# A change to a kernel

A Trainium2 kernel in raw Bass. Each change is traced through the code before it is run; then its result is given, and at the end why.

## The inputs

From the reference program:

~~~python
D_MODEL = 2048
BATCH = 1
SEQ = 256
DEPTH = 2
N_A_LAYERS = DEPTH // 2
N_B_LAYERS = DEPTH - N_A_LAYERS
SSM_EXPAND = 2
D_INNER = SSM_EXPAND * D_MODEL
SSM_HEADDIM = 64
N_SSM_HEADS = D_INNER // SSM_HEADDIM
N_SSM_GROUPS = 8
HEADS_PER_GROUP = N_SSM_HEADS // N_SSM_GROUPS
D_STATE = 128
CONV_W = 4
SSD_CHUNK = 128
GN = N_SSM_GROUPS * D_STATE
CONV_DIM = D_INNER + 2 * GN
D_IN_PROJ = D_INNER + CONV_DIM + N_SSM_HEADS
HEAD_DIM = 64
N_Q_HEADS = D_MODEL // HEAD_DIM
N_KV_HEADS = 8
Q_PER_KV = N_Q_HEADS // N_KV_HEADS
WINDOW = 128
KV_WIDTH = N_KV_HEADS * HEAD_DIM
ROPE_THETA = 10000.0
ATTN_SCALE = 1.0 / math.sqrt(HEAD_DIM)
D_FF = 4 * D_MODEL
DEEPNORM_ALPHA = (2.0 * DEPTH) ** 0.25
DEEPNORM_BETA = (8.0 * DEPTH) ** -0.25
LN_EPS = 1e-5
RMS_EPS = 1e-5
kernel_name = 'yoco_ssd_swa_sink_hybrid'
_drawn_inputs = setup_inputs
def setup_inputs(seed: int = 0) -> dict:
    key = jax.random.key(seed)
    ks = jax.random.split(key, 20)
    f32 = jnp.float32
    nrm = lambda k, shape, scale: jax.random.normal(k, shape, f32) * scale
    x = jax.random.normal(ks[0], (BATCH, SEQ, D_MODEL), f32)
    a_w_in = nrm(ks[1], (N_A_LAYERS, D_MODEL, D_IN_PROJ), D_MODEL ** -0.5)
    a_conv_w = nrm(ks[2], (N_A_LAYERS, CONV_W, CONV_DIM), CONV_W ** -0.5)
    a_conv_b = nrm(ks[3], (N_A_LAYERS, CONV_DIM), 0.02)
    dt0 = jnp.exp(jax.random.uniform(ks[4], (N_A_LAYERS, N_SSM_HEADS), f32,
                                     math.log(1e-3), math.log(1e-1)))
    a_dt_bias = dt0 + jnp.log(-jnp.expm1(-dt0))
    a_A_log = jnp.log(jax.random.uniform(ks[5], (N_A_LAYERS, N_SSM_HEADS), f32, 1.0, 16.0))
    a_D = 1.0 + nrm(ks[6], (N_A_LAYERS, N_SSM_HEADS), 0.1)
    a_norm_w = 1.0 + nrm(ks[7], (N_A_LAYERS, D_INNER), 0.02)
    a_w_out = nrm(ks[8], (N_A_LAYERS, D_INNER, D_MODEL), DEEPNORM_BETA * D_INNER ** -0.5)
    kv_w = jnp.concatenate([
        nrm(ks[9], (D_MODEL, KV_WIDTH), D_MODEL ** -0.5),
        nrm(ks[10], (D_MODEL, KV_WIDTH), DEEPNORM_BETA * D_MODEL ** -0.5)], axis=1)
    b_w_q = nrm(ks[11], (N_B_LAYERS, D_MODEL, N_Q_HEADS * HEAD_DIM), D_MODEL ** -0.5)
    b_sinks = nrm(ks[12], (N_B_LAYERS, N_Q_HEADS), 0.5)
    b_w_o = nrm(ks[13], (N_B_LAYERS, N_Q_HEADS * HEAD_DIM, D_MODEL),
                DEEPNORM_BETA * (N_Q_HEADS * HEAD_DIM) ** -0.5)
    mlp_w1 = nrm(ks[14], (DEPTH, D_MODEL, D_FF), DEEPNORM_BETA * D_MODEL ** -0.5)
    mlp_w2 = nrm(ks[15], (DEPTH, D_FF, D_MODEL), DEEPNORM_BETA * D_FF ** -0.5)
    ln_g = 1.0 + nrm(ks[16], (DEPTH, 2, D_MODEL), 0.02)
    ln_b = nrm(ks[17], (DEPTH, 2, D_MODEL), 0.02)
    return {'x': x, 'a_w_in': a_w_in, 'a_conv_w': a_conv_w, 'a_conv_b': a_conv_b,
            'a_dt_bias': a_dt_bias, 'a_A_log': a_A_log, 'a_D': a_D, 'a_norm_w': a_norm_w,
            'a_w_out': a_w_out, 'kv_w': kv_w, 'b_w_q': b_w_q, 'b_sinks': b_sinks,
            'b_w_o': b_w_o, 'mlp_w1': mlp_w1, 'mlp_w2': mlp_w2, 'ln_g': ln_g, 'ln_b': ln_b}
def setup_inputs(seed=0):
    import zlib
    import numpy as np
    out = dict(_drawn_inputs(seed))
    spreads = {}
    factors = {'a_conv_b': 6.149, 'a_norm_w': 23.728, 'b_sinks': 29.712}
    for name, (base, spread) in spreads.items():
        noise = np.random.default_rng([zlib.crc32(name.encode()), seed]).standard_normal(out[name].shape)
        drawn = base * np.exp(spread * noise) if base else spread * noise
        out[name] = __import__('jax').numpy.asarray(drawn.astype(out[name].dtype))
    for name, factor in factors.items():
        out[name] = (out[name] * factor).astype(out[name].dtype)
    return out
~~~

## The kernel

This version passes the check below. Parts that the changes do not touch are left out, as marked.

~~~python
from collections import defaultdict
from contextlib import contextmanager
import numpy as np
import concourse.bass as bass
from concourse import mybir
F32 = mybir.dt.float32
F32R = mybir.dt.float32r
ACT = mybir.ActivationFunctionType
ALU = mybir.AluOpType
AX = mybir.AxisListType
P = 128
T = 256
NH = T // P
D = 2048
KT = D // P
DI = 4096
NG = 8
GH = 8
HD = 64
GW = GH * HD
DS = 128
NHD = NG * GH
# ... lines 23 to 26 left out
BLK = 512
# ... lines 28 to 30 left out
NEG = -1.0e30
COL_Z, COL_XS, COL_B, COL_C, COL_DT = 0, DI, 2 * DI, 2 * DI + NG * DS, 2 * DI + 2 * NG * DS
CH = 1024
RAW = 4
RING = 8
# ... lines 36 to 42 stand in the diff
        self.eng, self.by_dma = eng, by_dma
        self.n = defaultdict(int)
        self.base = defaultdict(int)
    def step(self, sem):
        return 16 if sem in self.by_dma else 1
    def up(self, sem):
        self.n[sem] += 1
        return self.step(sem)
    def now(self, sem, back=0):
        return (self.base[sem] + (self.n[sem] - back)) * self.step(sem)
    def next(self, sem, k=1):
        self.n[sem] += k
        return self.now(sem)
# ... lines 56 to 58 left out
    def loop(self, times, before, times_of):
        start = dict(self.n)
        per = {sem: times_of * (n - before.get(sem, 0)) for sem, n in start.items()}
        with self.eng.Fori(0, times) as i:
            for sem, k in per.items():
                if k:
                    self.base[sem] = i * k
            yield i
        for sem, n in self.n.items():
            assert n - start.get(sem, 0) == per.get(sem, 0), (sem, n - start.get(sem, 0), per.get(sem, 0))
        for sem, k in per.items():
            self.base[sem] = 0
            self.n[sem] = start[sem] + k * times
def build(nc, t, out):
# ... lines 73 to 78 left out
    cross_out = nc.alloc_semaphore("cross_out")
    dve_step = nc.alloc_semaphore("dve_step")
    pool_step = nc.alloc_semaphore("pool_step")
    selection_ready = nc.alloc_semaphore("selection_ready")
    heads_selected = nc.alloc_semaphore("heads_selected")
    nab_ready = nc.alloc_semaphore("nab_ready")
    uexp_ready = nc.alloc_semaphore("uexp_ready")
# ... lines 86 to 91 stand in the diff
    z_tanh_done = nc.alloc_semaphore("z_tanh_done")
    xdt_ready = nc.alloc_semaphore("xdt_ready")
    m_ready = nc.alloc_semaphore("m_ready")
    y_ready = nc.alloc_semaphore("y_ready")
    y_squared = nc.alloc_semaphore("y_squared")
# ... lines 97 to 111 left out
    full = [nc.alloc_semaphore(f"full{b}") for b in range(8)]
    free = [nc.alloc_semaphore(f"free{b}") for b in range(8)]
# ... lines 114 to 125 left out
    at = [(nc.sbuf_base + 31) // 32 * 32]
    def place(name, shape, dt=F32, offset=None):
        size = int(np.prod(shape[1:])) * 4
        if offset is None:
            offset = at[0]
            at[0] += (size + 31) // 32 * 32
        return nc.alloc_sbuf_tensor_at(name, shape, dt, offset=offset)
    raw = place("raw", [P, RAW, CH])
    whi = place("whi", [P, RING, CH], F32R)
    wlo = place("wlo", [P, RING, CH], F32R)
    actA = place("actA", [P, KT, 2, T], F32R)
    y_at = at[0]
    actB = place("actB", [P, KT, 2, T], F32R)
    yT = place("yT", [P, DI // P, T], F32, y_at)
    res_at = at[0]
# ... lines 141 to 153 stand in the diff
    lng = place("lng", [P, 4, KT])
    lnb = place("lnb", [P, 4, KT])
    dt = place("dt", [P, NH, NHD])
    te = place("te", [P, NHD])
    ecs = place("ecs", [P, NHD])
    Dsk = place("Dsk", [P, NHD])
    cosb = place("cosb", [P, NH, 32])
    sinb = place("sinb", [P, NH, 32])
    sink = place("sink", [P, 32])
    small = place("small", [P, 112])
    scr = (at[0] + 31) // 32 * 32
    space = nc.sbuf_usable_end - scr
    def region(start, limit):
        pos = [start]
        def put(name, shape, dtype=F32):
            x = place(name, shape, dtype, pos[0])
            pos[0] += (int(np.prod(shape[1:])) * 4 + 31) // 32 * 32
            assert pos[0] <= limit, (name, pos[0] - limit)
            return x
        return put
    end = nc.sbuf_usable_end
    put = region(res_at, res_at + NH * D * 4)
    em = put("em", [P, NH, GH * P])
    xdt = put("xdt", [P, NH, GW])
    xD = put("xD", [P, NH, GW])
    xin = place("xin", [P, NH, D], F32, res_at)
# ... lines 180 to 186 stand in the diff
    zs = put("zs", [P, NH, GW])
    xde = put("xde", [P, GW])
    bcb = put("bcb", [P, 3, P])
    st = put("st", [P, GW])
    put = region(y_at, y_at + KT * 2 * T * 4)
    kst = put("kst", [P, K_END])
# ... lines 193 to 195 left out
    dtb = put("dtb", [P, NHD])
    alg = put("alg", [P, NHD])
    eA = put("eA", [P, NHD])
# ... lines 199 to 205 stand in the diff
    gb = place("gb", [P, 2, D], F32, scr)
    put = region(scr + 2 * D * 4, end)
    mcross = put("mcross", [P, 2, T])
    fb = put("fb", [P, 2, T])
    fsq = put("fsq", [P, 2, T])
    hf = put("hf", [P, 2, BLK])
    put = region(scr + 2 * D * 4, end)
    ropeA = put("ropeA", [P, BLK])
    ropeB = put("ropeB", [P, BLK])
# ... lines 215 to 225 stand in the diff
    mvb = small[:, 10:14].rearrange("p (c k) -> p c k", c=2)
    bst = small[:, 16:64].rearrange("p (c k) -> p c k", c=2)
    mx, mm_, nm, sb_, es, rs, den, rinv = [small[:, 64 + 4 * i:68 + 4 * i] for i in range(8)]
    def column_chunk(w, r, c, n=BLK):
        rows = CH // n * P
        return w[bass.ds(r, rows), bass.ds(c, n)].rearrange("(k p) n -> p k n", p=P)
    def group_chunks(g, first=False):
        cols = [COL_B + g * DS, COL_C + g * DS] + [COL_XS + g * GW + i * P for i in range(4)]
        if first:
            cols.insert(2, COL_DT - NHD)
# ... lines 236 to 250 left out
    with block:
        @block.sync
        def _(e):
# ... lines 254 to 284 left out
            before = dict(C.n)
# ... lines 286 to 292 left out
            def mlp(layer):
                before = dict(C.n)
# ... lines 295 to 314 left out
        def _(e):
# ... lines 316 to 326 left out
            def row_tile(b, act, ready={}, inside={}):
# ... lines 328 to 330 left out
                for h in range(2):
                    s = chunk()
                    for k in range(8):
# ... lines 334 to 341 left out
                        last = e.matmul(ps[:, b, T:2 * T], wlo[:, s, w], act[:, kt, 0, :],
                                        start=False, stop=(kt == KT - 1))
                    last.then_inc(w_used, C.up(w_used))
            def column_chunk_products(b0, act, c, ready=0):
# ... lines 346 to 348 left out
                for k in range(2):
                    kt = 2 * c + k
                    w = slice(k * BLK, (k + 1) * BLK)
                    for h in range(NH):
# ... lines 353 to 355 left out
                        last = e.matmul(ps[:, b0 + h, :], act[:, kt, 1, tk], whi[:, s, w], start=False,
# ... lines 357 to 368 left out
            def column_block_by_halves(b0, act, ready=((), ()), after=((), ())):
                slots = []
                for h in range(NH):
                    fill(b0 + h)
                    tk = slice(h * P, (h + 1) * P)
                    for c in range(8):
# ... lines 375 to 378 left out
                        for k in range(2):
# ... lines 380 to 384 left out
                            last = e.matmul(ps[:, b0 + h, :], act[:, kt, 1, tk], hi_w, start=False, stop=(kt == KT - 1))
# ... lines 386 to 396 left out
            def transposes(b, tiles, counted=True):
                fill(b, counted)
                for i, x in enumerate(tiles):
                    last = e.transpose(ps[:, b, i * P:(i + 1) * P], x, ident[:, :])
                last.then_inc(full[b], C.up(full[b]))
# ... lines 402 to 406 left out
            def vector_transposes():
                e.wait_ge(vectors_in, C.next(vectors_in, 6))
                fill(6)
                for k in range(5):
                    last = e.transpose(ps[:, 6, k * 48:(k + 1) * 48], vst[0:48, k, :], ident[0:48, 0:48])
                last = e.transpose(ps[:, 6, 240:272], nst[0:32, :], ident[0:32, 0:32])
                last.then_inc(full[6], C.up(full[6]))
                fill(7)
                for k in range(2):
                    last = e.transpose(ps[:, 7, k * 64:(k + 1) * 64], gst[0:64, k, :], ident[0:64, 0:64])
                last.then_inc(full[7], C.up(full[7]))
# ... lines 418 to 423 left out
            def dt_sums():
# ... lines 425 to 427 left out
                for c in range(NH):
                    last = e.matmul(ps[:, 4, c * NHD:(c + 1) * NHD], kst[:, K_TRI:K_TRI + P],
                                    dv[:, 11, c * NHD:(c + 1) * NHD], start=True, stop=True)
                last.then_inc(full[4], C.up(full[4]))
                fill(5)
                e.matmul(ps[:, 5, 0:NHD], kst[:, K_STRI:K_STRI + P], dv[:, 11, 0:NHD],
# ... lines 434 to 440 stand in the diff
                    transposes(4 + c, [xT[:, par, 2 + i, c * P:(c + 1) * P] for i in range(4)])
                fill(6)
                e.transpose(ps[:, 6, 0:P], xT[:, par, 0, 0:P], ident[:, :])
                for c in range(NH):
                    tk = slice(c * P, (c + 1) * P)
                    last = e.matmul(ps[:, 6, (1 + c) * P:(2 + c) * P], xT[:, par, 0, tk], xT[:, par, 1, tk],
                                    start=True, stop=True)
# ... lines 448 to 465 stand in the diff
                e.wait_ge(m_ready, C.next(m_ready))
                fill(b)
                for h in range(GH):
                    last = e.matmul(ps[:, b, h * HD:(h + 1) * HD], em[:, c, h * P:(h + 1) * P],
                                    xdt[:, c, h * HD:(h + 1) * HD], start=True, stop=True)
                last.then_inc(full[b], C.up(full[b]))
            def s4():
                e.wait_ge(xdt_ready, C.next(xdt_ready))
                fill(4)
                e.matmul(ps[:, 4, :], bcb[:, 0, :], xde[:, :], start=True, stop=True).then_inc(full[4], C.up(full[4]))
                intra(0, 5)
            def s5(par):
# ... lines 478 to 480 left out
                e.matmul(ps[:, 6, :], xT[:, par, 1, P:T], st[:, :], start=True, stop=True).then_inc(
# ... lines 482 to 510 left out
            before = dict(C.n)
# ... lines 512 to 529 left out
            def mlp(by_halves):
# ... lines 531 to 533 left out
                before = dict(C.n)
# ... lines 535 to 551 left out
            def scores(b, c, j):
                kv = 2 * b + j
                if c == 0:
# ... lines 555 to 557 left out
                    for i in range(4):
                        last = e.matmul(ps[:, 4, i * P:(i + 1) * P], qT[:, i, 0:P], kz[:, kv, 0:P],
# ... lines 560 to 562 left out
                for half in range(2):
# ... lines 564 to 567 left out
                    for i in range(2):
                        last = e.matmul(ps[:, 4 + half, i * T:(i + 1) * T], qT[:, 2 * half + i, P:T], kz[:, kv, :],
# ... lines 570 to 579 left out
            def values(b, c, j):
# ... lines 581 to 584 left out
                for i in range(4):
                    for kc in range(1 + c):
                        last = e.matmul(ps[:, 6, i * HD:(i + 1) * HD], pT[:, (1 + c) * i + kc, :],
# ... lines 588 to 619 left out
            for b in range(QB):
                b0 = 2 * ((b + 1) % 2)
# ... lines 622 to 638 left out
        def _(e):
            C = Counts(e, by_dma)
            C.n[w_used] = -1
            def split_weights():
                i = C.n[w_hi_done]
                if i < TOTAL:
                    s, r = i % RING, i % RAW
                    e.wait_ge(loaded[r], C.next(loaded[r]))
                    e.activation(whi[:, s, :], raw[:, r, :], ACT.Copy).then_inc(w_hi_done, C.up(w_hi_done))
# ... lines 648 to 652 left out
            def products():
                e.wait_ge(w_used, C.now(w_used))
            def hi(dst, src):
                e.activation(dst, src, ACT.Copy).then_inc(act_hi_done, C.up(act_hi_done))
# ... lines 657 to 664 left out
            x_hi(1)
            split_weights()
            x_hi(2)
            x_hi(3)
            for _ in range(LEAD - 1):
                split_weights()
            C.n[full[6]] += 1
            C.n[full[7]] += 1
# ... lines 673 to 681 stand in the diff
            def dt_cross():
                products()
                e.activation(dth[:, 0, :], ps[:, 4, T:2 * T], ACT.Copy).then_inc(cross_out, C.up(cross_out))
            def dt_exp():
                C.n[full[5]] += 1
                e.wait_ge(nab_ready, C.next(nab_ready))
                e.activation(dv[:, 2, :], dv[:, 1, :], ACT.Exp).then_inc(uexp_ready, C.up(uexp_ready))
            def dt_decays():
                e.wait_ge(cs_ready, C.next(cs_ready))
                e.activation(ecs[:, :], dv[:, 9, NHD:2 * NHD], ACT.Exp)
                e.wait_ge(full[5], C.next(full[5]))
# ... lines 693 to 704 stand in the diff
            def z_tanh():
                products()
                for c in range(NH):
# ... lines 708 to 720 stand in the diff
                C.n[full[4]] += 1
            def square(c):
                e.wait_ge(y_ready, C.next(y_ready))
                e.activation(em[:, c, 0:GW], yb[:, c, :], ACT.Square, accum_out=ss[:, c:c + 1]).then_inc(
                    y_squared, C.up(y_squared))
                if c:
                    C.n[full[6]] += 1
                    C.n[full[7]] += 1
            def scale_y():
                e.wait_ge(rstd_ready, C.next(rstd_ready))
                for c in range(NH):
                    e.activation(xdt[:, c, :], yb[:, c, :], ACT.Copy, scale=rstd[:, c:c + 1]).then_inc(
                        y_normed, C.up(y_normed))
            def first_group():
# ... lines 735 to 737 left out
                cross(0)
# ... lines 739 to 811 left out
            before = dict(C.n)
# ... lines 813 to 843 left out
            def affine(l, h, g, buf):
# ... lines 845 to 847 left out
                for i in range(4):
                    kt = 4 * g + i
                    last = e.activation(buf[:, 1, i * P:(i + 1) * P], ps[:, bank, i * P:(i + 1) * P], ACT.Identity,
                                        bias=lnb[:, l, kt:kt + 1], scale=lng[:, l, kt:kt + 1])
                last.then_inc(act_affine, C.up(act_affine))
# ... lines 853 to 860 left out
            def norm(l, buf, taken=6):
# ... lines 862 to 865 left out
                for h in range(NH):
# ... lines 867 to 873 left out
                    affine(l, h, 2, buf)
                    affine_of_dve(h, 3, buf)
# ... lines 876 to 881 left out
                hi(actB[:, i, 0, :], fsq[:, i % 2, :])
            def mlp_slab(taken=0):
# ... lines 884 to 896 stand in the diff
                before = dict(C.n)
                mlp_slab()
                with C.loop(2, before, 1):
                    mlp_slab()
                mlp_slab(taken)
            for b, k in FULLS[0].items():
# ... lines 903 to 907 left out
            def kz_out():
                for h in range(NH):
                    e.wait_ge(full[6 + h], C.next(full[6 + h]))
                    for j in range(2):
                        rows = slice(j * HD, (j + 1) * HD)
                        last = e.activation(kz[rows, :, h * P:(h + 1) * P].rearrange("p (t j) n -> p t j n", j=2)[:, :, j, :],
                                            tiles(6 + h)[rows, :, :], ACT.Copy)
                    last.then_inc(free[6 + h], C.up(free[6 + h]))
            def qT_out():
                for h in range(NH):
                    e.wait_ge(full[6 + h], C.next(full[6 + h]))
                    e.activation(qT[:, :, h * P:(h + 1) * P], tiles(6 + h), ACT.Copy).then_inc(
                        free[6 + h], C.up(free[6 + h]))
            def exps(c):
# ... lines 922 to 932 left out
                e.activation(es[:, :], sb_[:, :], ACT.Exp).then_inc(exps_ready, C.up(exps_ready))
# ... lines 934 to 975 left out
        def _(e):
            C = Counts(e, by_dma)
            C.n[w_used] = -1
            def split_weights():
                i = C.n[w_split]
                if i < TOTAL:
                    s, r = i % RING, i % RAW
                    e.wait_ge(w_hi_done, C.next(w_hi_done))
                    e.tensor_tensor(wlo[:, s, :], raw[:, r, :], whi[:, s, :].bitcast(F32), ALU.subtract).then_inc(
# ... lines 985 to 988 left out
            def products():
                e.wait_ge(w_used, C.now(w_used))
            def lo(dst, src, hi_part, done=act_split):
                e.wait_ge(act_hi_done, C.next(act_hi_done))
                e.tensor_tensor(dst, src, hi_part.bitcast(F32), ALU.subtract).then_inc(done, C.up(done))
            def tiles(b):
                return ps[:, b, :].rearrange("p (t n) -> p t n", n=P)
            def heads(x, n=GH):
                return x.rearrange("p (h d) -> p h d", h=n)
            def per_head(x, g):
                return x[:, bass.ds(g * GH, GH)].unsqueeze(2).broadcast_to([P, GH, HD])
            def x_lo(g):
                for h in range(NH):
                    b = 2 + (2 * g + h) % 6
                    e.wait_ge(full[b], C.next(full[b]))
# ... lines 1004 to 1009 stand in the diff
            x_lo(2)
            x_lo(3)
            for _ in range(LEAD - 1):
                split_weights()
            def vectors_out():
                e.wait_ge(full[6], C.next(full[6]))
                cwv = cw[:, :].rearrange("p (g s k) -> p g s k", g=NG, s=6)
# ... lines 1017 to 1032 left out
            def dt_add():
                e.wait_ge(cross_out, C.next(cross_out))
                e.tensor_tensor(dth[:, 1, :], ps[:, 4, 0:T], dth[:, 0, :], ALU.add).then_inc(free[4], C.up(free[4]))
                e.wait_ge(free[4], C.now(free[4]))
                e.memset(small[:, 95:96], 0.0).then_inc(dt_summed, C.up(dt_summed))
            v, nab, u, den_, rec, s_, s2_, q_, lp, cs, dA = [dv[:, i, :] for i in (0, 1, 2, 3, 4, 5, 6, 7, 8, 9, 11)]
            def softplus():
                e.wait_ge(per_head_in, C.next(per_head_in, 3))
                e.wait_ge(full[5], C.next(full[5]))
                e.tensor_tensor(v.rearrange("p (c h) -> p c h", c=NH),
                                ps[:, 5, 0:2 * P].rearrange("p (c n) -> p c n", c=NH)[:, :, NHD:2 * NHD],
                                dtb[:, :].unsqueeze(1).broadcast_to([P, NH, NHD]), ALU.add).then_inc(
                                    free[5], C.up(free[5]))
                e.wait_ge(free[5], C.now(free[5]))
                e.scalar_tensor_tensor(nab, v, -1.0, v, ALU.mult, ALU.min).then_inc(nab_ready, C.up(nab_ready))
                e.wait_ge(uexp_ready, C.next(uexp_ready))
                e.tensor_scalar(den_, u, 2.0, None, ALU.add).then_inc(dve_step, C.up(dve_step))
# ... lines 1050 to 1052 left out
                e.tensor_tensor(s_, u, rec, ALU.mult).then_inc(dve_step, C.up(dve_step))
                e.wait_ge(dve_step, C.now(dve_step))
                e.tensor_tensor(s2_, s_, s_, ALU.mult).then_inc(dve_step, C.up(dve_step))
                e.wait_ge(dve_step, C.now(dve_step))
                e.tensor_scalar(q_, s2_, 1.0 / 15, None, ALU.mult).then_inc(dve_step, C.up(dve_step))
                e.wait_ge(dve_step, C.now(dve_step))
                for k in (13, 11, 9, 7, 5, 3):
                    e.scalar_tensor_tensor(q_, q_, 1.0 / k, s2_, ALU.add, ALU.mult).then_inc(dve_step, C.up(dve_step))
                    e.wait_ge(dve_step, C.now(dve_step))
                e.scalar_tensor_tensor(lp, q_, 1.0, s_, ALU.add, ALU.mult).then_inc(dve_step, C.up(dve_step))
                e.wait_ge(dve_step, C.now(dve_step))
                e.tensor_scalar(lp, lp, 2.0, None, ALU.mult).then_inc(dve_step, C.up(dve_step))
                e.wait_ge(dve_step, C.now(dve_step))
                dtf = dt[:, :, :].rearrange("p c h -> p (c h)")
                e.scalar_tensor_tensor(dtf, v, 0.0, lp, ALU.max, ALU.add).then_inc(dve_step, C.up(dve_step))
                e.wait_ge(dve_step, C.now(dve_step))
                e.scalar_tensor_tensor(
                    dv[:, 11, :].rearrange("p (c h) -> p c h", c=NH), dt[:, :, :], -1.0,
                    eA[:, :].unsqueeze(1).broadcast_to([P, NH, NHD]), ALU.mult, ALU.mult).then_inc(dt_ready, C.up(dt_ready))
            def dt_sums():
                e.wait_ge(full[4], C.next(full[4]))
                e.tensor_copy(cs, ps[:, 4, 0:2 * NHD]).then_inc(free[4], C.up(free[4]))
# ... lines 1075 to 1083 stand in the diff
                C.n[full[6]] += 1
            def conv(i, par):
# ... lines 1086 to 1092 stand in the diff
                    dve_step, C.up(dve_step))
                e.wait_ge(dve_step, C.now(dve_step))
                for k in (2, 1):
                    e.scalar_tensor_tensor(xh[:, x, :], xpad[:, x, k:k + T], w[k], xh[:, x, :], ALU.mult, ALU.add).then_inc(
                        dve_step, C.up(dve_step))
                    e.wait_ge(dve_step, C.now(dve_step))
                e.scalar_tensor_tensor(xh[:, x, :], xpad[:, x, 0:T], w[0], xh[:, x, :], ALU.mult, ALU.add).then_inc(
                    conv_done, C.up(conv_done))
            def silu(i, par):
                e.wait_ge(tanh_done, C.next(tanh_done))
                e.scalar_tensor_tensor(xT[:, par, i, :], thb[:, i % 2, :], 1.0, xh[:, i % 2, :],
                                                  ALU.add, ALU.mult).then_inc(xT_ready, C.up(xT_ready))
            def z_out():
                for c in range(NH):
                    e.wait_ge(z_tanh_done, C.next(z_tanh_done))
                    e.scalar_tensor_tensor(zs[:, c, :], yb[:, c, :], 1.0, ps[:, 2 + c, :],
                                                                ALU.add, ALU.mult).then_inc(
                                                                    free[2 + c], C.up(free[2 + c]))
            def d1(c, g):
                e.wait_ge(full[4 + c], C.next(full[4 + c]))
                e.tensor_tensor(heads(xdt[:, c, :]), heads(ps[:, 4 + c, :]), per_head(dt[:, c, :], g),
                                                 ALU.mult).then_inc(dve_step, C.up(dve_step))
                e.tensor_tensor(heads(xD[:, c, :]), heads(ps[:, 4 + c, :]), per_head(Dsk, g),
                                                     ALU.mult).then_inc(free[4 + c], C.up(free[4 + c]))
                if c:
# ... lines 1118 to 1128 stand in the diff
            def gate(c):
                e.scalar_tensor_tensor(yb[:, c, :], yb[:, c, :], 0.5, zs[:, c, :], ALU.mult, ALU.mult).then_inc(
                    y_ready, C.up(y_ready))
            def d4():
                e.wait_ge(full[5], C.next(full[5]))
                e.tensor_tensor(yb[:, 0, :], ps[:, 5, :], xD[:, 0, :], ALU.add).then_inc(free[5], C.up(free[5]))
# ... lines 1135 to 1138 left out
            def d5(g):
                e.wait_ge(full[6], C.next(full[6]))
                e.tensor_tensor(heads(xde[:, :]), heads(ps[:, 6, :]), per_head(ecs, g), ALU.mult).then_inc(
                    free[6], C.up(free[6]))
                e.wait_ge(free[6], C.now(free[6]))
                e.tensor_tensor(xde[:, :], xde[:, :], xD[:, 1, :], ALU.add).then_inc(dve_step, C.up(dve_step))
                e.wait_ge(dve_step, C.now(dve_step))
                e.wait_ge(full[7], C.next(full[7]))
                e.tensor_tensor(yb[:, 1, :], ps[:, 7, :], xde[:, :], ALU.add).then_inc(free[7], C.up(free[7]))
                e.wait_ge(free[7], C.now(free[7]))
                gate(1)
            def d8(c, g):
                e.wait_ge(full[4 + c], C.next(full[4 + c]))
                e.tensor_tensor(
                    yT[:, bass.ds(4 * g, 4), c * P:(c + 1) * P], tiles(4 + c),
                    nw[:, bass.ds(4 * g, 4)].unsqueeze(2).broadcast_to([P, 4, P]), ALU.mult).then_inc(
# ... lines 1155 to 1192 left out
            def group(g, par):
                step()
                e.tensor_copy(cwg[:, par, :], cw[:, bass.ds(g * 30, 30)]).then_inc(dve_step, C.up(dve_step))
# ... lines 1196 to 1198 left out
                z_out()
                step()
                conv(0, par)
# ... lines 1202 to 1207 stand in the diff
                conv(1, par)
                step()
# ... lines 1210 to 1234 left out
            before = dict(C.n)
# ... lines 1236 to 1251 left out
            def add(nb, h, first=False):
# ... lines 1253 to 1259 left out
            def block_stats(nb, h):
                b = 2 * (nb % 2) + h
                e.wait_ge(free[b], C.now(free[b]))
                e.bn_stats(bst[:, h, nb * 6:(nb + 1) * 6], res[:, h, nb * BLK:(nb + 1) * BLK]).then_inc(
# ... lines 1264 to 1268 left out
            g7 = NG - 1
            step()
# ... lines 1271 to 1276 stand in the diff
            d23(0)
            step()
# ... lines 1279 to 1307 left out
            def affine(l, h, g, buf):
                e.wait_ge(full[4 + g], C.next(full[4 + g]))
                e.wait_ge(act_split, C.now(act_split))
                for i in range(4):
                    kt = 4 * g + i
                    last = e.tensor_scalar(buf[:, 0, i * P:(i + 1) * P], ps[:, 4 + g, i * P:(i + 1) * P],
# ... lines 1314 to 1412 left out
            def mlp():
                before = dict(C.n)
# ... lines 1415 to 1544 left out
            assert all(C.n[full[b]] == k for b, k in FULLS[2].items()), {b: C.n[full[b]] for b in FULLS[2]}
            norm(2, hf)
            mlp()
            last_norm()
# ... lines 1549 to 1557 stand in the diff
                e.tensor_tensor(var, var, epsilon, ALU.add).then_inc(pool_step, C.up(pool_step))
                e.wait_ge(pool_step, C.now(pool_step))
                e.tensor_tensor(rstd, var, mhalf, ALU.pow).then_inc(rstd_ready, C.up(rstd_ready))
            def norm_rstd():
                for h in range(NH):
                    e.wait_ge(mean_var_ready, C.next(mean_var_ready))
                    e.tensor_tensor(var[:, h:h + 1], mvb[:, h, 1:2], epsilon[:, h:h + 1], ALU.add).then_inc(
                        pool_step, C.up(pool_step))
                    e.wait_ge(pool_step, C.now(pool_step))
                    e.tensor_tensor(rstd[:, h:h + 1], var[:, h:h + 1], mhalf[:, h:h + 1], ALU.pow).then_inc(
                        rstd_ready, C.up(rstd_ready))
            for dst, src in ((vst[0:48, 0:4, :], t["conv_w"][0].rearrange("k (t p) -> t k p", p=P)),
# ... lines 1570 to 1573 left out
                             (sink[:, :], t["sinks"].broadcast_to([P, 32]))):
                e.dma_start(dst, src).then_inc(vectors_in, C.up(vectors_in))
            for dst, src in ((dtb, t["dt_bias"]), (alg, t["A_log"]), (Dsk, t["Dskip"])):
                e.dma_start(dst[:, :], src.broadcast_to([P, NHD])).then_inc(per_head_in, C.up(per_head_in))
# ... lines 1578 to 1597 stand in the diff
            def gains(l):
                for i, src in enumerate((t["ln_g"], t["ln_b"])):
                    e.dma_start(gb[:, i, :], src[l // 2, l % 2:l % 2 + 1, :].broadcast_to([P, D])).then_inc(
                        gains_in, C.up(gains_in))
            norm_rstd()
            e.wait_ge(w_used, C.next(w_used, 2 + NG * GROUP_CHUNKS + 2 * SLAB_CHUNKS))
# ... lines 1604 to 1608 left out
            e.wait_ge(res_ready, C.next(res_ready))
            gains(2)
            norm_rstd()
# ... lines 1612 to 1618 stand in the diff
    c = np.zeros((P, K_END), np.float32)
# ... lines 1620 to 1629 stand in the diff
        c[:, K_COS + 32 * h:K_COS + 32 * h + 32] = np.cos(ang[h * P:(h + 1) * P])
        c[:, K_SIN + 32 * h:K_SIN + 32 * h + 32] = np.sin(ang[h * P:(h + 1) * P])
# ... lines 1632 to 1654 left out
~~~

## The check

Each version is built for the chip and then run in the instruction-level simulator with its race detector on. The run must end, and the outputs must be finite and agree with the reference within bounds. A version can fail by a data race, a semaphore race, a deadlock, NaN or inf, wrong values, a read of memory that it has not written, or a refusal by the build. The simulator fills memory that was never written with NaN and refuses most reads of bytes that still belong to an earlier tile.

## Change 1, to the kernel above

~~~diff
--- before.py
+++ after.py
@@ -36,7 +36,7 @@
 LEAD = 6
 GROUP_CHUNKS = 20
 SLAB_CHUNKS = 32
-K_ID, K_TRI, K_STRI, K_SMASK, K_AMASK, K_SEL, K_COS, K_SIN, K_END = 0, 128, 256, 384, 512, 768, 832, 896, 960
+K_ID, K_TRI, K_STRI, K_AMASK, K_SEL, K_COS, K_SIN, K_END = 0, 128, 256, 384, 640, 672, 736, 800
 OUTPUT_PIECES = [(h, slice(c, c + BLK)) for h in range(NH) for c in range(0, D, BLK)]
 class Counts:
     def __init__(self, eng, by_dma):
@@ -86,6 +86,8 @@
     dt_ready = nc.alloc_semaphore("dt_ready")
     cs_ready = nc.alloc_semaphore("cs_ready")
     cs_split = nc.alloc_semaphore("cs_split")
+    cs_turned = nc.alloc_semaphore("cs_turned")
+    decayed = nc.alloc_semaphore("decayed")
     conv_done = nc.alloc_semaphore("conv_done")
     tanh_done = nc.alloc_semaphore("tanh_done")
     xT_ready = nc.alloc_semaphore("xT_ready")
@@ -141,13 +143,13 @@
     res = place("res", [P, NH, D])
     ident = place("ident", [P, P])
     ident_r = place("ident_r", [P, P], F32R)
-    smask_r = place("smask_r", [P, P], F32R)
+    tri = place("tri", [P, P])
     amask_r = place("amask_r", [P, 2, P], F32R)
-    cs2 = place("cs2", [P, NH, P], F32R)
-    ncs2 = place("ncs2", [P, NH, P], F32R)
-    sel2 = place("sel2", [P, NHD])
+    csx = place("csx", [P, NH, 2, P], F32R)
+    css = place("css", [P, NH, 2, P], F32R)
+    selg = place("selg", [P, 4 * GH])
     sel_at = at[0]
-    sel8 = place("sel8", [P, GH, P], F32R)
+    csm = place("csm", [P, GH, P], F32R)
     cw = place("cw", [P, NG * 6 * 5])
     cwg = place("cwg", [P, 2, 30])
     nw = place("nw", [P, DI // P])
@@ -180,7 +182,6 @@
     put = region(scr, end)
     xT = put("xT", [P, 2, 6, T])
     xpad = put("xpad", [P, 2, 3 + T + 1])
-    crossb = put("crossb", [P, 2, T])
     xh = put("xh", [P, 2, T])
     thb = put("thb", [P, 2, T])
     yb = put("yb", [P, NH, GW])
@@ -199,7 +200,7 @@
     dv = put("dv", [P, 12, NH * NHD])
     dth = place("dth", [P, 2, T], F32, y_at + 16 * 1024)
     csr = place("csr", [P, NH, NHD], F32R, y_at + 24 * 1024)
-    cshl = place("cshl", [P, NH, 2, NHD], F32, y_at + 25 * 1024)
+    csrc = place("csrc", [P, 2, NH, NG, 4, GH], F32, y_at + 25 * 1024)
     assert y_at + 16 * 1024 > y_at + 4 * (K_END + 5 * P + P + 2 * P + 3 * NHD + 12 * P)
     act1 = place("act1", [P, KT, 2, T], F32R, scr)
     hf_early = place("hf_early", [P, 2, BLK], F32, y_at)
@@ -215,11 +216,11 @@
     qtok = put("qtok", [P, NH, BLK])
     kz = put("kz", [P, KV, T])
     vtok = place("vtok", [P, NH, BLK], F32, sel_at)
-    otok = put("otok", [P, BLK])
     put = region(scr, scr + 2 * D * 4)
     pb = put("pb", [P, 4, T])
     pT = put("pT", [P, 8, P])
     qT = put("qT", [P, 4, T])
+    otok = put("otok", [P, BLK])
     ps = nc.alloc_psum_tensor("ps", [P, 8, BLK], F32)
     ss, var, rstd = small[:, 0:2], small[:, 2:4], small[:, 4:6]
     mhalf, per_gw, epsilon = [small[:, k:k + 2] for k in (8, 96, 98)]
@@ -434,7 +435,9 @@
                                        start=True, stop=True).then_inc(full[5], C.up(full[5]))
             def cs_transposes():
                 e.wait_ge(cs_split, C.next(cs_split))
-                transposes(6, [cshl[:, c, :, :].rearrange("p a n -> p (a n)") for c in range(NH)])
+                for k in range(2):
+                    transposes(6 + k, [csrc[:, k, c, 4 * i:4 * i + 4, :, :].rearrange("p g a n -> p (g a n)")
+                                       for c in range(NH) for i in range(2)])
             def s1(par):
                 e.wait_ge(xT_ready, C.now(xT_ready))
                 for c in range(NH):
@@ -448,18 +451,14 @@
                 last.then_inc(full[6], C.up(full[6]))
             def seg(c, hh, b):
                 fill(b)
-                o = ps[:, b, :].rearrange("p (h n) -> p h n", h=4)
-                e.matmul(o, ident_r[:, :], smask_r[:, :].unsqueeze(1).broadcast_to([P, 4, P]), start=True, stop=False)
-                e.matmul(o, ncs2[:, c, :], sel8[:, 4 * hh:4 * hh + 4, :], start=False, stop=False)
-                for h in range(4):
-                    last = e.matmul(ps[:, b, h * P:(h + 1) * P], sel8[:, 4 * hh + h, :], cs2[:, c, :],
-                                    start=False, stop=(h == 3))
-                last.then_inc(full[b], C.up(full[b]))
+                e.matmul(ps[:, b, :].rearrange("p (h n) -> p h n", h=4), css[:, c, 0, :], csm[:, 4 * hh:4 * hh + 4, :],
+                         start=True, stop=True).then_inc(full[b], C.up(full[b]))
             def s2():
                 e.wait_ge(heads_selected, C.next(heads_selected))
                 seg(0, 0, 7)
                 seg(0, 1, 6)
             def s3():
+                e.wait_ge(heads_selected, C.next(heads_selected))
                 seg(1, 0, 7)
                 seg(1, 1, 6)
             def intra(c, b):
@@ -673,9 +672,9 @@
             def constants_out():
                 e.wait_ge(consts_in, C.next(consts_in))
                 e.activation(ident_r[:, :], ident[:, :], ACT.Copy)
-                e.activation(smask_r[:, :], kst[:, K_SMASK:K_SMASK + P], ACT.Copy)
+                e.activation(tri[:, :], kst[:, K_TRI:K_TRI + P], ACT.Copy)
                 e.activation(amask_r[:, :, :].rearrange("p a n -> p (a n)"), kst[:, K_AMASK:K_AMASK + 2 * P], ACT.Copy)
-                e.activation(sel2[:, :], kst[:, K_SEL:K_SEL + NHD], ACT.Copy).then_inc(
+                e.activation(selg[:, :], kst[:, K_SEL:K_SEL + 4 * GH], ACT.Copy).then_inc(
                     selection_ready, C.up(selection_ready))
                 e.wait_ge(per_head_in, C.next(per_head_in, 3))
                 e.activation(eA[:, :], alg[:, :], ACT.Exp)
@@ -693,12 +692,22 @@
                 e.activation(te[:, :], ps[:, 5, 0:NHD], ACT.Exp).then_inc(free[5], C.up(free[5]))
             def dt_cs2():
                 e.wait_ge(full[6], C.next(full[6]))
-                e.activation(cs2[:, :, :].rearrange("p c n -> p (c n)"), ps[:, 6, 0:T], ACT.Copy)
-                e.activation(ncs2[:, :, :].rearrange("p c n -> p (c n)"), ps[:, 6, 0:T], ACT.Copy,
-                                           scale=-1.0).then_inc(free[6], C.up(free[6]))
-            def cross(i, b0=0, buf=crossb):
+                e.activation(csx[:, :, :, :].rearrange("p c t n -> p (c t n)"), ps[:, 6, :], ACT.Copy).then_inc(
+                    free[6], C.up(free[6]))
+                e.wait_ge(full[7], C.next(full[7]))
+                e.activation(css[:, :, :, :].rearrange("p c t n -> p (c t n)"), ps[:, 7, :], ACT.Copy).then_inc(
+                    free[7], C.up(free[7]))
+                e.wait_ge(free[6], C.now(free[6]))
+                e.wait_ge(free[7], C.now(free[7]))
+                e.activation(var, ident[:, 0:2], ACT.Copy, scale=0.0).then_inc(cs_turned, C.up(cs_turned))
+            def cross(i):
                 products()
-                e.activation(buf[:, i % 2, :], ps[:, b0 + i % 2, T:2 * T], ACT.Copy).then_inc(cross_out, C.up(cross_out))
+                e.activation(xpad[:, i % 2, 3:3 + T], ps[:, i % 2, T:2 * T], ACT.Copy).then_inc(
+                    cross_out, C.up(cross_out))
+            def mlp_cross(i):
+                products()
+                e.activation(mcross[:, i % 2, :], ps[:, 4 + i % 2, T:2 * T], ACT.Copy).then_inc(
+                    cross_out, C.up(cross_out))
             def tanh(i):
                 e.wait_ge(conv_done, C.next(conv_done))
                 e.activation(thb[:, i % 2, :], xh[:, i % 2, :], ACT.Tanh).then_inc(tanh_done, C.up(tanh_done))
@@ -708,13 +717,15 @@
                     e.activation(yb[:, c, :], ps[:, 2 + c, :], ACT.Tanh, scale=0.5).then_inc(
                         z_tanh_done, C.up(z_tanh_done))
             def a1():
-                e.wait_ge(full[6], C.next(full[6]))
-                e.activation(bcb[:, :, :].rearrange("p a n -> p (a n)"), ps[:, 6, 0:3 * P], ACT.Copy).then_inc(
-                    free[6], C.up(free[6]))
+                C.n[full[6]] += 1
             def decay(c):
                 for hh, b in ((0, 7), (1, 6)):
                     e.wait_ge(full[b], C.next(full[b]))
-                    e.activation(em[:, c, hh * BLK:(hh + 1) * BLK], ps[:, b, :], ACT.Exp).then_inc(free[b], C.up(free[b]))
+                    e.activation(em[:, c, hh * BLK:(hh + 1) * BLK], ps[:, b, :], ACT.Relu, scale=-1.0).then_inc(
+                        free[b], C.up(free[b]))
+                for b in (7, 6):
+                    e.wait_ge(free[b], C.now(free[b]))
+                e.activation(em[:, c, :], em[:, c, :], ACT.Exp, scale=-1.0).then_inc(decayed, C.up(decayed))
             def a4():
                 e.wait_ge(full[4], C.next(full[4], 2))
                 e.activation(st[:, :], ps[:, 4, :], ACT.Copy).then_inc(free[4], C.up(free[4]))
@@ -884,13 +895,13 @@
                 for i in range(SLAB_CHUNKS):
                     step()
                     if i and i % 2 == 0:
-                        cross(i // 2 - 1, 4, mcross)
+                        mlp_cross(i // 2 - 1)
                     if i > 1 and i % 2:
                         f_hi(i // 2 - 1)
                 for i in range(SLAB_CHUNKS - taken):
                     step()
                     if i == 0:
-                        cross(15, 4, mcross)
+                        mlp_cross(15)
                     if i == 1:
                         f_hi(15)
             def mlp(taken=0):
@@ -1004,6 +1015,7 @@
                     tk = slice(h * P, (h + 1) * P)
                     lo(actA[:, 4 * g:4 * g + 4, 1, tk], tiles(b), actA[:, 4 * g:4 * g + 4, 0, tk])
             e.memset(xpad[:, :, 0:3], 0.0)
+            e.memset(csrc[:, :, :, :, :, :].rearrange("p k c g a n -> p (k c g a n)"), 1.0)
             x_lo(0)
             x_lo(1)
             split_weights()
@@ -1075,9 +1087,14 @@
                 e.wait_ge(free[4], C.now(free[4]))
                 e.tensor_copy(csr[:, :, :], cs.rearrange("p (c h) -> p c h", c=NH)).then_inc(cs_ready, C.up(cs_ready))
                 e.wait_ge(cs_ready, C.now(cs_ready))
-                e.tensor_copy(cshl[:, :, 0, :], csr[:, :, :].bitcast(F32))
-                e.tensor_tensor(cshl[:, :, 1, :], cs.rearrange("p (c h) -> p c h", c=NH),
-                                             csr[:, :, :].bitcast(F32), ALU.subtract).then_inc(cs_split, C.up(cs_split))
+                hi_cs = csr[:, :, :].bitcast(F32).rearrange("p c (g n) -> p c g n", n=GH)
+                all_cs = cs.rearrange("p (c g n) -> p c g n", c=NH, n=GH)
+                e.tensor_copy(csrc[:, 0, :, :, 0, :], hi_cs)
+                e.tensor_tensor(csrc[:, 0, :, :, 1, :], all_cs, hi_cs, ALU.subtract)
+                e.tensor_scalar(csrc[:, 1, :, :, 2, :], hi_cs, -1.0, None, ALU.mult)
+                e.tensor_tensor(csrc[:, 1, :, :, 3, :], hi_cs, all_cs, ALU.subtract).then_inc(cs_split, C.up(cs_split))
+                C.n[free[7]] += 1
+                C.n[full[7]] += 1
                 C.n[free[5]] += 1
                 C.n[full[5]] += 1
                 C.n[free[6]] += 1
@@ -1086,7 +1103,7 @@
                 x = i % 2
                 w = [cwg[:, par, i * 5 + k:i * 5 + k + 1] for k in range(5)]
                 e.wait_ge(cross_out, C.next(cross_out))
-                e.tensor_tensor(xpad[:, x, 3:3 + T], ps[:, x, 0:T], crossb[:, x, :], ALU.add).then_inc(
+                e.tensor_tensor(xpad[:, x, 3:3 + T], ps[:, x, 0:T], xpad[:, x, 3:3 + T], ALU.add).then_inc(
                     free[x], C.up(free[x]))
                 e.wait_ge(free[x], C.now(free[x]))
                 e.tensor_scalar(xh[:, x, :], xpad[:, x, 3:3 + T], w[3], w[4], ALU.mult, ALU.add).then_inc(
@@ -1118,11 +1135,17 @@
                     e.wait_ge(dve_step, C.now(dve_step))
                     e.tensor_tensor(heads(xde[:, :]), heads(xdt[:, 0, :]), per_head(te, g), ALU.mult).then_inc(
                         xdt_ready, C.up(xdt_ready))
+            def bc_out():
+                e.wait_ge(full[6], C.next(full[6]))
+                e.tensor_copy(bcb[:, 0, :], ps[:, 6, 0:P])
+                e.tensor_tensor(bcb[:, 1:3, :], ps[:, 6, P:3 * P].rearrange("p (c n) -> p c n", c=NH),
+                                tri[:, :].unsqueeze(1).broadcast_to([P, NH, P]), ALU.mult).then_inc(
+                                    free[6], C.up(free[6]))
             def d23(c):
-                e.wait_ge(free[7], C.next(free[7]))
-                e.wait_ge(free[6], C.next(free[6], 1 if c else 2))
-                C.n[full[7]] += 1
-                C.n[full[6]] += 1 if c else 2
+                e.wait_ge(decayed, C.next(decayed))
+                for b in (6, 7):
+                    C.n[free[b]] += 1
+                    C.n[full[b]] += 1
                 x = em[:, c, :].rearrange("p (h n) -> p h n", h=GH)
                 e.tensor_tensor(x, x, bcb[:, 1 + c, :].unsqueeze(1).broadcast_to([P, GH, P]), ALU.mult).then_inc(
                     m_ready, C.up(m_ready))
@@ -1202,6 +1225,7 @@
                 step()
                 d1(0, g - 1)
                 step()
+                bc_out()
                 silu(0, par)
                 d1(1, g - 1)
                 step()
@@ -1271,6 +1295,7 @@
             silu(5, 1)
             split_y(0)
             z_out()
+            bc_out()
             d1(0, g7)
             d1(1, g7)
             step()
@@ -1549,9 +1574,13 @@
         @block.gpsimd
         def _(e):
             C = Counts(e, by_dma)
-            def select(g):
-                e.tensor_copy(sel8[:, :, :], sel2[:, bass.ds(g * GH, GH)].unsqueeze(2)
-                                          .broadcast_to([P, GH, P])).then_inc(heads_selected, C.up(heads_selected))
+            def select(g, c):
+                i = g // 4
+                e.tensor_tensor(csm[:, :, :], csx[:, c, i, :].bitcast(F32).unsqueeze(1).broadcast_to([P, GH, P]),
+                                selg[:, (g % 4) * GH:(g % 4 + 1) * GH].unsqueeze(2).broadcast_to([P, GH, P]),
+                                ALU.mult).then_inc(heads_selected, C.up(heads_selected))
+            def seg_read(g, c):
+                e.wait_ge(full[6], 3 + 4 * g + 2 + c)
             def group_rstd():
                 e.tensor_tensor(var, ss, per_gw, ALU.mult).then_inc(pool_step, C.up(pool_step))
                 e.wait_ge(pool_step, C.now(pool_step))
@@ -1578,20 +1607,18 @@
             for x, value in ((mhalf, -0.5), (per_gw, 1.0 / GW), (epsilon, EPS)):
                 e.memset(x, value)
             e.wait_ge(selection_ready, C.next(selection_ready))
-            e.memset(var, 0.0).then_inc(pool_step, C.up(pool_step))
-            select(0)
-            def turn(g):
-                e.wait_ge(m_ready, C.next(m_ready, 2))
-                select(g)
+            e.wait_ge(cs_turned, C.next(cs_turned))
+            select(0, 0)
+            for g in range(NG):
+                seg_read(g, 0)
+                select(g, 1)
+                if g + 1 < NG:
+                    seg_read(g, 1)
+                    if g == 3:
+                        e.tensor_copy(css[:, :, 0, :], css[:, :, 1, :])
+                    select(g + 1, 0)
                 e.wait_ge(y_squared, C.next(y_squared, 2))
                 group_rstd()
-            before = dict(C.n)
-            turn(1)
-            with C.loop(NG - 2, before, 1) as i:
-                turn(i + 2)
-            e.wait_ge(m_ready, C.next(m_ready, 2))
-            e.wait_ge(y_squared, C.next(y_squared, 2))
-            group_rstd()
             e.wait_ge(yT_done, C.next(yT_done))
             for h in range(NH):
                 e.dma_start(res[:, h, :], t["x"][0, h * P:(h + 1) * P, :]).then_inc(x_again_in, C.up(x_again_in))
@@ -1612,7 +1639,7 @@
             e.wait_ge(res_ready, C.next(res_ready))
             gains(3)
             norm_rstd()
-FULLS = {0: {4: 26, 5: 27, 6: 35, 7: 26}, 2: {4: 46, 5: 39, 6: 76, 7: 51}}
+FULLS = {0: {4: 26, 5: 27, 6: 35, 7: 27}, 2: {4: 46, 5: 39, 6: 76, 7: 52}}
 TOTAL = 2 + NG * GROUP_CHUNKS + 2 * SLAB_CHUNKS + 8 * 2 * SLAB_CHUNKS + 16 + 32 + 32
 def constants():
     i = np.arange(P)
@@ -1620,10 +1647,10 @@
     c[:, K_ID:K_ID + P] = np.eye(P)
     c[:, K_TRI:K_TRI + P] = i[:, None] <= i[None, :]
     c[:, K_STRI:K_STRI + P] = i[:, None] > i[None, :]
-    c[:, K_SMASK:K_SMASK + P] = np.where(i[:, None] <= i[None, :], 0.0, NEG)
     c[:, K_AMASK:K_AMASK + P] = np.where(i[None, :] > i[:, None], 0.0, NEG)
     c[:, K_AMASK + P:K_AMASK + 2 * P] = np.where(i[None, :] <= i[:, None], 0.0, NEG)
-    c[:, K_SEL:K_SEL + NHD] = i[:, None] % NHD == np.arange(NHD)[None, :]
+    at = np.arange(4 * GH)
+    c[:, K_SEL:K_SEL + 4 * GH] = (i[:, None] // 32 == at[None, :] // GH) & (i[:, None] % GH == at[None, :] % GH)
     freq = np.float32(10000.0) ** (-np.arange(0, HD, 2, dtype=np.float32) / np.float32(HD))
     ang = np.arange(T, dtype=np.float32)[:, None] * freq[None, :]
     for h in range(NH):
~~~

### Trace

1. Hunks in order.
- Constants lose the mask; K_SEL becomes 32 columns, K_END 800.
- `cs_turned` and `decayed` are new semaphores.
- `tri`, `csx`, `css`, `selg`, `csm` replace `smask_r`, `cs2`, `ncs2`, `sel2`, `sel8`.
- `crossb` goes, `csrc` replaces `cshl`, and `otok` moves.
- PE: `cs_transposes` fills banks 6 and 7; `seg` is one matmul; `s3` waits for `heads_selected`.
- ACT: `constants_out`, `dt_cs2`, `cross` (into `xpad`), `mlp_cross`, `a1` (a count only), and `decay` as Relu, wait, Exp.
- DVE: memset of `csrc`, four writes in `dt_sums`, in-place add in `conv`, `bc_out`, and a `d23` that waits for `decayed`.
- Pool: `select(g, c)`, `seg_read`, and an unrolled loop over groups. FULLS of bank 7 rises by one.

2. Does the new algebra give the same decay? `csrc[:, 0]` holds hi and lo in a=0,1 and ones in a=2,3; `csrc[:, 1]` holds ones, then -hi and -lo. A transposed tile has row 32*(g%4)+8a+n. `selg` is 1 where `i // 32 == at // GH` and `i % GH == at % GH`, so four rows survive per head. The matmul gives cs(n) - cs(m). Relu with scale -1, then Exp with scale -1, gives exp(seg) for n>=m and 1 elsewhere. `tri` (row <= column) zeroes the rest inside `bcb`. Values agree, and exponents never go positive.

3. Space and aliases. `csrc` is 2\*2\*8\*4\*8\*4 = 4096 bytes at y_at + 25 KiB, ending at 29 KiB of 32; `csr` ends at 24.5 KiB. The assert sum is 4*(800+640+128+256+192+1536) = 14208, below 16384. `csm` is 4096 bytes, as `sel8` was, so `vtok` still fits at `sel_at`. Placed tensors grow by 2048 - 128 bytes and `crossb` returns 2048. With `otok` the second attention region holds 14 KiB of 16. The lines using `otok` beside `gb` are left out.

4. Is the `csrc` memset ordered before the later writes? All are on DVE, and `e.wait_ge(cs_ready, C.now(cs_ready))` waits on a later DVE instruction before the first of them. That closes it.

5. `cross` now writes `xpad[:, x, 3:]`, which `conv(i-2)` still reads after it increments `free[x]`. The last reader increments `conv_done`, and ACT's `tanh` waits for that. The ACT order of `cross(i)` against `tanh(i-2)` is left out, so this stays open.

6. Pool counts. Before the groups bank 6 is filled by the x transposes, `vector_transposes` and `cs_transposes`: 3. Each group adds s1, seg(0,1,6), seg(1,1,6), s5: 4, and 3+32 = 35 agrees with FULLS. `seg_read(0, 0)` waits for 5, the s2 fill; `seg_read(0, 1)` for 6, the s3 fill; at g=7, 33. PE matmuls complete in program order, so the bank-7 seg is done too. There are 1+8+7 = 16 selects for 16 PE waits. The `css` copy at g=3 follows `seg_read(3, 1)` and precedes `select(4, 0)`. No PE read of `csm` or `css` is overtaken.

7. `bc_out` and `d23` on DVE. `d23` reads `bcb[:, 1 + c, :]` without waiting on `free[6]` itself. The chain is `bc_out` → `free[6]` → PE `fill(6)` → `full[6]` → `decay` → `decayed` → `d23`, so the read is ordered. DVE counts `free[6]` as 1+1+1+1 per group, the old total of 4. `tensor_tensor` there has one PSUM input, which is legal.

8. `decay` on ACT is a new read after write on one engine. Relu writes `em[:, c, hh * BLK:...]` with `.then_inc(free[b], C.up(free[b]))`; then `e.wait_ge(free[b], C.now(free[b]))`; then Exp reads all of `em[:, c, :]`. Does `C.now(free[b])` on ACT name this Relu's increment? `C` is made per engine, and `now` returns only what that engine's code counted. The wait is exact only if ACT also counts DVE's increments of `free[6]` and `free[7]`.

9. DVE's increments in print: `bc_out` raises `free[6]` once per group, and `d5` raises `free[6]` and `free[7]` once each. ACT's printed bookkeeping for those: `a1` is only `C.n[full[6]] += 1`; `square` adds only `full[6]` and `full[7]`; after the vector transposes it again adds only `full[6]` and `full[7]`. None touches `C.n[free[...]]`. Before the change no printed ACT line waited on `free[6]` or `free[7]`, so that shortfall did no harm.

10. Numbers for bank 7, ignoring what `vectors_out` adds, since its increments are left out. ACT counts 1 after `dt_cs2`, 2 and 3 in group 0. The true value after group 0 is 4, with `d5`. In group 1, `decay(0)` counts to 4 and waits for 4, already true before its Relu finishes. Bank 6 in group 0 itself: `dt_cs2` 1, `bc_out` 2, so the value is 2 before the first Relu; ACT counts 2 and waits for 2, already met. In a middle group g=4 the true bank-7 value before `decay(0)` is 1+3\*4 = 13 while ACT waits for 1+2\*4+1 = 10. For g=7 it is 22 against 16. The `C.loop` base, i times ACT's own per-trip count, has the same shortfall.

11. Does another wait save Exp? Between the bank-6 Relu and Exp stand only the two `free` waits. The bank-6 Relu is the last before Exp, and its wait is the one already met in group 0. The Trainium skill's Bass-level rule that same-engine waits are often required applies, and its vector page reports stale reads with no semaphore, a ScalarE accumulator output included. Strict FIFO gives issue order, not visibility. So Exp's read and in-place write of `em` are unordered with the Relu writes.

12. Is it a semaphore race instead? The increments that meet the early wait (`dt_cs2`, `bc_out`) are ordered before it: PE's `fill(6)` needs them before the `full[6]` on which the Relu waits. The wait is stale rather than ambiguous, so the conflict shows on `em`.

13. `dt_cs2` uses the same short count before `cs_turned`. There the signalling activation follows on ACT and Pool waits for its completion, so this place is weaker than `decay`.

14. Forecast: algebra, space, full counts and Pool handshakes close. The first certain fault is the Exp in `decay(0)`, whose wait on `free[6]` is short by DVE's increments, leaving two ACT accesses to `em` unordered. A hidden ACT line counting those increments would undo this. The expected report is a data race.

Verdict before the run: it fails with a data race (chance of passing: 14 in 100).

### Result

The version failed with a data race.

~~~text
RaceCondition: Single-core race (core 0)
READ(em_77) without proper synchronization with prior op WRITE(em_77) which is Activation instruction #71, but this READ is only synchronized with Activation instructions through #69.
Prior Instruction I-13263 : ACT Activation wait:S[full7]>=4 out=[dt.float32@em_77_set:[[2048, 128], [1, 512]]] in=[dt.float32@ps_set+3584:[[4096, 128], [1, 512]], 0, -1, 0] func=ActivationFunctionType.Relu  update:S[free7]++1
Current Instruction I-13268 : ACT Activation wait:S[free6]>=2 out=[dt.float32@em_77_set:[[2048, 128], [1, 1024]]] in=[dt.float32@em_77_set:[[2048, 128], [1, 1024]], 0, -1, 0] func=ActivationFunctionType.Exp  update:S[decayed]++1
~~~

## Trying a fix

Steps 8 to 11 found it: the Exp waiting on free6>=2 is `decay(0)`'s, using ACT's own count, which omits DVE's increments; the bank-7 Relu, Activation #71, lies beyond #69. The repair needs a counter that ACT alone raises; `dt_cs2` has the same slip.

~~~diff
--- before.py
+++ after.py
@@ -694,11 +694,12 @@
                 e.wait_ge(full[6], C.next(full[6]))
                 e.activation(csx[:, :, :, :].rearrange("p c t n -> p (c t n)"), ps[:, 6, :], ACT.Copy).then_inc(
-                    free[6], C.up(free[6]))
+                    cs_turned, C.up(cs_turned))
                 e.wait_ge(full[7], C.next(full[7]))
                 e.activation(css[:, :, :, :].rearrange("p c t n -> p (c t n)"), ps[:, 7, :], ACT.Copy).then_inc(
-                    free[7], C.up(free[7]))
-                e.wait_ge(free[6], C.now(free[6]))
-                e.wait_ge(free[7], C.now(free[7]))
-                e.activation(var, ident[:, 0:2], ACT.Copy, scale=0.0).then_inc(cs_turned, C.up(cs_turned))
+                    cs_turned, C.up(cs_turned))
+                e.wait_ge(cs_turned, C.now(cs_turned))
+                for k in range(2):
+                    e.activation(var[:, k:k + 1], ident[:, k:k + 1], ACT.Copy, scale=0.0).then_inc(
+                        free[6 + k], C.up(free[6 + k]))
             def cross(i):
                 products()
@@ -723,8 +724,9 @@
                     e.wait_ge(full[b], C.next(full[b]))
                     e.activation(em[:, c, hh * BLK:(hh + 1) * BLK], ps[:, b, :], ACT.Relu, scale=-1.0).then_inc(
-                        free[b], C.up(free[b]))
-                for b in (7, 6):
-                    e.wait_ge(free[b], C.now(free[b]))
-                e.activation(em[:, c, :], em[:, c, :], ACT.Exp, scale=-1.0).then_inc(decayed, C.up(decayed))
+                        decayed, C.up(decayed))
+                e.wait_ge(decayed, C.now(decayed))
+                for hh, b in ((0, 7), (1, 6)):
+                    half = em[:, c, hh * BLK:(hh + 1) * BLK]
+                    e.activation(half, half, ACT.Exp, scale=-1.0).then_inc(free[b], C.up(free[b]))
             def a4():
                 e.wait_ge(full[4], C.next(full[4], 2))
@@ -1143,7 +1145,6 @@
                                     free[6], C.up(free[6]))
             def d23(c):
-                e.wait_ge(decayed, C.next(decayed))
                 for b in (6, 7):
-                    C.n[free[b]] += 1
+                    e.wait_ge(free[b], C.next(free[b]))
                     C.n[full[b]] += 1
                 x = em[:, c, :].rearrange("p (h n) -> p h n", h=GH)
@@ -1608,5 +1609,5 @@
                 e.memset(x, value)
             e.wait_ge(selection_ready, C.next(selection_ready))
-            e.wait_ge(cs_turned, C.next(cs_turned))
+            e.wait_ge(cs_turned, C.next(cs_turned, 2))
             select(0, 0)
             for g in range(NG):
~~~

Only ACT raises `decayed` and `cs_turned`, so its waits now count exactly its Relus and copies. Each `free[b]` rise comes after them, and `d23` waits on `free[6]` and `free[7]`, which DVE counts in full as before the change. The totals per group stay equal. The risk is a hidden second fault, chiefly `cross` overwriting `xpad` before an earlier `conv` has read it; the order there rests on left-out lines. Chance of passing: 70 in 100.

The patched version passed the check.

The run confirms that the Exps are ordered behind both Relus; no chip ran the patched version. The patch cures the fault: ACT waits on a count that ACT alone raises. It gives up one overlap, since banks 6 and 7 stay taken until the Exp halves instead of being released by the Relus. The `dt_cs2` slip rests on the left-out `vectors_out`, and no run tested that hunk alone. The sentence "The repair needs a counter that ACT alone raises" is too strict: adding the missing increments to ACT's own `C.n[free[b]]` would also make the wait name the Relus.

## Why change 1 failed

The rule comes from the code of `now`: its value names the intended increment only if the waiting engine's count includes every other engine's increments, apart from those ordered after the wait or after the increments that it counts. Before the change, `decay` needed no such wait. Its Exp read PSUM and wrote `em`, and the next access, DVE's in `d23`, waited on `free` with DVE's count.

On a chip the harm is unclear: the vector page reports stale same-engine reads on VectorE and for a ScalarE accumulator output, and this ACT read of a tile that ACT has just written was not run on a chip.

The trace in hindsight. The decision came in steps 8 to 11; the run bears them out.

Step 10 set aside what `vectors_out` adds, and that hid the bank-7 wait in group 0. Had nothing else raised `free[7]` earlier, ACT's wait for 2 would have named its own Relu and ordered it; the message shows that it did not. One earlier release, likely that of `vectors_out`, explains this. With it, "is 4, with `d5`" becomes 5, "1+3\*4 = 13" becomes 14 and "22" becomes 23. If bank 6 is released likewise, "the value is 2 before the first Relu" becomes 3.

Step 12's pair (`dt_cs2`, `bc_out`) is then likely the vector release and `dt_cs2`, with `bc_out` third. Step 13's short count rests on that same release; the patched version replaces that wait too.

The open doubts of steps 3 (`otok` beside `gb`) and 5 (`cross` into `xpad`) rested on left-out lines. The patched version keeps both and passes the simulator.

To carry over. When a change adds a wait on a semaphore that several engines increment, and the count is kept per engine, add up every engine's increments that can come before the one the wait is meant for. A short count that was harmless while unused can let the new wait pass early.
